# A change to a kernel

A Trainium2 kernel in raw Bass. Each change is traced through the code before it is run; then its result is given, and at the end why.

## The inputs

From the reference program:

~~~python
D_MODEL = 1024
BATCH = 1
SEQ = 512
DEPTH = 2
GRID_W = 64
NA_HEADS = 4
NA_HEAD_DIM = 64
NA_KH = 8
NA_KW = 16
NA_QB = 16
MLA_HEADS = 4
MLA_Q_LORA = 256
MLA_KV_LORA = 128
MLA_NOPE = 64
MLA_ROPE = 32
MLA_V = 64
GQA_HEADS = 8
GQA_KV_HEADS = 2
GQA_HEAD_DIM = 64
N_BRANCHES = 3
FFN_HIDDEN = -(-8 * D_MODEL // (3 * 256)) * 256
Q_BLOCK = 128
ROPE_THETA = 10000.0
AXIAL_THETA = 10000.0
NORM_EPS = 1e-6
N_MOD = 6
DEPTH_2 = 1
CHUNK = 64
EPS = 1e-6
D_A = D_MODEL
CONV_A = 3
D_B = D_MODEL
LRU_HEADS = 16
LRU_BW = D_B // LRU_HEADS
CONV_B = 4
LRU_C = 8.0
D_C = D_MODEL
RWKV_HEAD = 64
RWKV_HEADS = D_C // RWKV_HEAD
R_W = 64
R_A = 64
R_V = 32
R_G = 128
LNX_EPS = RWKV_HEAD * 1e-5
D_FF = 4 * D_MODEL
N_BRANCH = 3
COLS_A = 3 * D_A
COLS_B = 2 * D_B
COLS_GATE = N_BRANCH * D_MODEL
COLS_C = 3 * D_C + R_W + R_A + R_G
N_IN = COLS_A + COLS_B + COLS_GATE + COLS_C
_drawn_inputs = setup_inputs
def setup_inputs(seed=0):
    out = dict(first_inputs(seed))
    for name, value in second_inputs(seed + 1).items():
        if name != "x":
            out[name + "_2"] = value
    return out
def setup_inputs(seed=0):
    import zlib
    import numpy as np
    out = dict(_drawn_inputs(seed))
    spreads = {}
    factors = {'norm_mix_g': 5.019,
     'na_rpb': 4.078,
     'mla_q_norm_g': 8.0,
     'mla_kv_norm_g': 7.279,
     'gqa_q_norm_g': 8.0,
     'gqa_k_norm_g': 8.0,
     'merge_b_2': 8.0,
     'lru_conv_b_2': 8.0,
     'lru_ba_2': 172.362,
     'lru_bi_2': 64.0,
     'rwkv_w2_2': 8.0,
     'rwkv_a0_2': 5.005,
     'rwkv_a2_2': 4.858,
     'rwkv_lnx_g_2': 4.56,
     'rwkv_lnx_b_2': 33.58}
    for name, (base, spread) in spreads.items():
        noise = np.random.default_rng([zlib.crc32(name.encode()), seed]).standard_normal(out[name].shape)
        drawn = base * np.exp(spread * noise) if base else spread * noise
        out[name] = __import__('jax').numpy.asarray(drawn.astype(out[name].dtype))
    for name, factor in factors.items():
        out[name] = (out[name] * factor).astype(out[name].dtype)
    return out
~~~

## The kernel

This version passes the check below. Parts that the changes do not touch are left out, as marked.

~~~python
from contextlib import ExitStack, contextmanager
import numpy as np
import concourse.bass as bass
from concourse import mybir
ALU = mybir.AluOpType
ACT = mybir.ActivationFunctionType
AX_X = mybir.AxisListType.X
F32 = mybir.dt.float32
F32R = mybir.dt.float32r
P = 128
S = 512
D = 1024
KD = D // P
DEPTH = 2
GRID = 64
SKEW = 127 + GRID - 1
FFN = 2816
KF = FFN // P
NMOD = 6
EPS = 1e-6
# ... lines 21 to 31 left out
NA, GQA, MLA, STEPS_ATT = 0, 8, 24, 32
# ... lines 33 to 37 left out
    def add(kind, n, steps, last=True):
# ... lines 39 to 94 left out
R_LAYER = 6
# ... lines 96 to 100 left out
G_LAYER = G_DOWN + 3 * KD
# ... lines 102 to 132 left out
P_GU = P_OUT + KD
P_DOWN = P_GU + 2 * KF
P_LAYER = P_DOWN + KD
# ... lines 136 to 143 left out
    due, after, starts, done = {}, [], {}, 0
# ... lines 145 to 159 left out
        after[n] = max(after[n], after[n - 1])
# ... lines 161 to 182 left out
C_BANK, C_UNIT = 6, 2
CH = 4
RATE = 0.6065306597126334
LNX_EPS = 64e-5
LEVELS = 6
(W_MUK, W_MUV, W_MUR, W_W0, W_A0, W_KK, W_KA, W_RK, W_LG, W_LB, W_CB, W_CW, W_BA, W_BI, W_AP, W_CA, W_MB
 ) = (0, 1, 2, 3, 4, 5, 6, 7, 8, 9, 10, 11, 15, 16, 17, 18, 21)
W_M = 24
X_N1, X_N2, X_FIN, X_MU, X_F1 = 0, 8, 16, 24, 26
# ... lines 192 to 198 left out
ACC, SC, PT, OB, SUM = 0, 2, 4, 6, 7
# ... lines 200 to 202 left out
class Count:
    def __init__(self, const=0, terms=()):
        self.const, self.terms = const, tuple(terms)
    def __add__(self, n):
        return Count(self.const + n, self.terms)
    def __sub__(self, n):
        return self + -n
    def at(self, var, coef):
        return Count(self.const, self.terms + ((var, coef),))
    def half(self):
        assert all(c % 2 == 0 for _, c in self.terms)
        return Count(self.const // 2, ((v, c // 2) for v, c in self.terms))
    def mod(self, n):
        assert all(c % n == 0 for _, c in self.terms)
        return self.const % n
    def value(self):
        out = self.const
        for v, c in self.terms:
            out = v * c + out
        return out
class Steps:
    def __init__(self, eng, sem, per_loop, passed):
        self.passed = passed
        self.eng, self.sem, self.at, self.per_loop = eng, sem, Count(0), per_loop
    def __call__(self, ins):
        ins.then_inc(self.sem, 1)
        self.at = self.at + 1
    def sync(self):
        self.eng.wait_ge(self.sem, self.at.value())
    @contextmanager
    def loop(self, name, n, start=0):
        per = self.per_loop.get(name, 0)
        self.eng.sem_inc(self.passed, 1)
# ... lines 236 to 248 left out
def build(nc, x, c, weights, ada_b, vec1, rpb, vec2_in, vecx_in, tables1, out):
    dram_bias = nc.dram_tensor("bias_rows", (DEPTH * 4 * 15, 127), F32, kind="Internal")
    dram_toeplitz = nc.dram_tensor("bias_toeplitz", (DEPTH * 4, GRID, 15, SKEW), F32, kind="Internal")
    with ExitStack() as ctx:
        def sb(name, shape, dt=F32, into=None):
            return (into or ctx).enter_context(nc.sbuf_tensor(name, shape, dt))
        def sem(name):
            return ctx.enter_context(nc.semaphore(name))
        ps = ctx.enter_context(nc.psum_tensor("ps", [P, 8, S], F32))
        xT = sb("xT", [P, KD, S])
        hR = sb("hR", [P, 2, KD, S], F32R)
        raw = sb("raw", [P, RING, 1024])
        wR = sb("wR", [P, RING, 2, 1024], F32R)
# ... lines 262 to 271 stand in the diff
        region = ExitStack()
        with region:
            mod = sb("mod", [P, DEPTH * NMOD * KD], into=region)
            adab = sb("adab", [P, DEPTH * NMOD * KD], into=region)
            vl = sb("vl", [P, DEPTH * V_LAYER], into=region)
            lvec = sb("lv", [P, V_LAYER], into=region)
# ... lines 278 to 280 left out
            cs = sb("cs", [P, D], into=region)
            with ExitStack() as r:
                oT = sb("oT", [P, 2, 8, S], F32R, into=r)
                with ExitStack() as r2:
# ... lines 285 to 294 left out
                    with ExitStack() as r3:
                        bias = sb("bias", [P, 4, 14, GRID], into=r3)
# ... lines 297 to 306 left out
        passed = sem("passed")
        with ExitStack() as r:
            mR = sb("mR", [P, 2, KD, S], F32R, into=r)
            with ExitStack() as r2:
                vec2 = sb("vec2", [P, KD, W_M], into=r2)
                half2 = sb("half2", [P, KD, W_M], into=r2)
                lev = sb("lev", [P, 2, P], into=r2)
                cm = sb("cm", [P, LEVELS + 4, 64], into=r2)
                omu = sb("omu", [P, KD, 3], into=r2)
                k1 = sb("k1", [P, KD], into=r2)
                sp = sb("sp", [P, 8, KD], into=r2)
# ... lines 318 to 320 left out
                shf = sb("shf", [P, 2, S + 4], into=r2)
# ... lines 322 to 328 left out
                mats = {n: sb("rw_" + n, [P, 2, CH, P], into=r2) for n in ("MT", "GB", "GK", "TT")}
# ... lines 330 to 337 left out
        (s_in2, vec2_ready, sp_abs, sp_exp, sp_w, sp_ln, xw_ready, xw_tanh, xin_ready, shifted, uhi_ready, u_ready, d_ready,
         e_ready, la_ready, lru_ex, lq_ready, lmul_ready, igate_used, agate_used, gelu_used, prep_ready, bn_in, bn_sum, bn_used, kk_floor, k_scaled, r_scaled,
         mat_ready, mat_used, mat_out, mat_in, u_psum, u_sb, sa_psum, sa_sb, st_psum, st_sb, y_psum, y_sb, mean_ready,
         yc_ready, m_done, relu_ready, mlp_ready, xf_ready) = (sem(n) for n in (
# ... lines 342 to 346 left out
        s_in = sem("s_in")
        s_rows = sem("s_rows")
        s_pad = sem("s_pad")
        s_bias = sem("s_bias")
        raw_ready = [sem(f"raw_ready{i}") for i in range(RING)]
        hi_done = sem("hi_done")
        tile_ready = sem("tile_ready")
        tile_used = sem("tile_used")
        ada_used = sem("ada_used")
        cs_tanh = sem("cs_tanh")
        s_c = sem("s_c")
# ... lines 358 to 365 stand in the diff
        p_turned, p_copied = sem("p_turned"), sem("p_copied")
        rope_ready, mla_ready = sem("rope_ready"), sem("mla_ready")
        scores_ready, max_ready, probs_ready = sem("scores_ready"), sem("max_ready"), sem("probs_ready")
        exp_done, pv_done, ot_used = sem("exp_done"), sem("pv_done"), sem("ot_used")
        mg_ready = sem("mg_ready")
        up_tanh = sem("up_tanh")
        act_ready = sem("act_ready")
        vec_done, act_done = sem("vec_done"), sem("act_done")
        fin_ready = sem("fin_ready")
        acc_ready = sem("acc_ready")
        s_out = sem("s_out")
        def evacuated(eng, p):
            eng.wait_ge(bank_free[p.mod(2)], ((p - p.mod(2)).half() + C_BANK + 1).value())
        def mixed(eng, kind, m):
# ... lines 380 to 383 left out
            else:
                eng.wait_ge(part_ready, PARTS * DEPTH + sum(not x[4] for x in MIX[:p + 1]))
# ... lines 386 to 391 left out
        def _(sp):
            sp.dma_start(cs[:], c.broadcast_to([P, D])).then_inc(s_c, 16)
            for r, (what, n) in enumerate(RAW):
                if r == RING:
                    for dst, src in ((xT, x), (adab, ada_b), (vl, vec1), (tab, tables1["axial"]), (vecx, vecx_in),
                                     (tabm, tables1["rope"]), (colmask, tables1["colmask"]), (ident, tables1["ident"]),
                                     (blk, tables1["blk"])):
                        sp.dma_start(dst[:], src).then_inc(s_in, 16)
                if r >= RING:
                    before, number = RAW[r - RING]
                    if before == "mod":
                        sp.wait_ge(ada_used, number + 1)
                    else:
                        sp.wait_ge(tile_ready, number + 1)
# ... lines 406 to 414 stand in the diff
                u, cols, r = g % RING, ring_source(g)[2], RAW_AT["tile", g]
                pool.wait_ge(raw_ready[r % RING], (r // RING + 1) * 16)
                if g >= RING:
                    pool.wait_ge(tile_used, g - RING + 1)
                nc.gpsimd.tensor_copy(wR[:, u, 0, 0:cols], raw[:, r % RING, 0:cols]).then_inc(hi_done, 1)
                pool.wait_ge(hi_done, g + 1)
                nc.gpsimd.tensor_tensor(wR[:, u, 1, 0:cols], raw[:, r % RING, 0:cols], wR[:, u, 0, 0:cols], ALU.subtract
                                        ).then_inc(tile_ready, 1)
        @block.scalar
        def _(act):
# ... lines 425 to 431 left out
            A(ctanh[:], cs[:], ACT.Tanh, scale=0.5).then_inc(cs_tanh, 1)
# ... lines 433 to 439 left out
            def square(src, q):
                act.wait_ge(sq_used, (q + (1 - 2 + C_UNIT)).value())
                A(sq[:, q.mod(2), :], src, ACT.Square).then_inc(sq_ready, 1)
            def root(q, r, width, eps=0):
                act.wait_ge(sq_used, (q + (1 + C_UNIT)).value())
                act.wait_ge(root_used, (r + 1).value())
                A(rt, ps[:, SUM, :], ACT.Sqrt, bias=epsb[:, eps:eps + 1], scale=1.0 / width).then_inc(root_ready, 1)
            logs = []
            def inverse_root(q, r, width, eps=0):
                act.wait_ge(sq_used, (q + (1 + C_UNIT)).value())
                A(rt, ps[:, SUM, :], ACT.Ln, bias=epsb[:, eps:eps + 1], scale=1.0 / width).then_inc(log_ready, 1)
                logs.append(r)
                act.wait_ge(log_ready, len(logs))
                act.wait_ge(root_used, (r + 1).value())
                A(rs, rt, ACT.Exp, scale=-0.5).then_inc(root_ready, 1)
            def round_h(H, shift):
                for k in range(KD):
# ... lines 457 to 464 stand in the diff
            act.wait_ge(s_pad, 2)
            act.wait_ge(vec_done, 3)
            for l in range(DEPTH):
                Q, R, PR, TI = 24 * l, R_LAYER * l, P_LAYER * l, G_LAYER * l
                norm(Count(Q), Count(R), Count(PR - KD))
                round_h(2 * KD * l, SH_M)
                act.wait_ge(s_rows, 32 + 64 * (l + 1))
                for half in range(2):
                    for h in range(4):
                        src = dram_toeplitz.ap()[l * 4 + h, :, 1 - half:15 - half, GRID - 1:127]
                        act.dma_start(bias[64 * half:64 * half + 64, h], src).then_inc(s_bias, 16)
# ... lines 476 to 489 left out
                def evacuate(p):
                    kind, n = PRODS[p][:2]
                    bank = ACC + (PR + p) % 2
                    src, freed = ps[:, bank, :], bank_free[(PR + p) % 2]
# ... lines 494 to 496 left out
                    if kind == "in":
# ... lines 498 to 500 left out
                        scale = 0.125 if n in (0, 1) else 1.0 if gain is None else lvec[:, gain:gain + 1]
                        A(pj[:, n, :], src, ACT.Copy, scale=scale).then_inc(freed, 1)
# ... lines 503 to 506 left out
                    elif kind == "v":
                        A(pj[:, (8, 16)[n], :], src, ACT.Copy).then_inc(freed, 1)
                    else:
# ... lines 510 to 513 left out
                        A(sg[:, j % 2, :], src, ACT.Tanh, scale=0.5).then_inc(freed, 1)
                def roots(t):
# ... lines 516 to 519 left out
                    act.wait_ge(sq_used, q + 1 + C_UNIT)
                    act.wait_ge(root_used, r + 1)
                    if t == 7:
                        A(rt[:, 0:8], ps[:, SUM, 0:8], ACT.Sqrt, bias=epsb[:, 0:1], scale=1.0 / 64)
                        A(rt[:, 8:12], ps[:, SUM, 8:12], ACT.Sqrt, bias=epsb[:, 0:1], scale=1.0 / 256).then_inc(root_ready, 1)
                    else:
                        A(rt[:, 12:36], ps[:, SUM, 12:36], ACT.Sqrt, bias=epsb[:, 0:1], scale=1.0 / 64).then_inc(root_ready, 1)
# ... lines 527 to 530 left out
                for s in range(STEPS_ATT + 1):
# ... lines 532 to 540 left out
                    for h in range(2):
# ... lines 542 to 544 left out
                        scale = (1.0 if s < GQA else
# ... lines 546 to 558 left out
                norm(Count(Q + 16), Count(R + 5), Count(PR + P_OUT))
                round_h(2 * KD * l + KD, SH_F)
                with done.loop("gu", KF // 2) as i:
                    for j in range(2):
                        act.wait_ge(act_ready, Count(j - 2 + C_UNIT + 1 + KF * l).at(i, 2).value())
                        act.wait_ge(tile_used, Count(TI + G_GU + 2 * j + 1).at(i, 4).value())
# ... lines 565 to 595 stand in the diff
                A(dst, ps[:, ACC + p.mod(2), :], func, **kw).then_inc(bank_free[p.mod(2)], 1)
            for j in range(2):
                bank_to(shf[:, j, 3:S + 3], Count(P_B2 + j), Count(G_B2 + j))
            act.wait_ge(xw_ready, 1)
# ... lines 600 to 605 stand in the diff
                b = mix_bank(kind, m)
                mixed(act, kind, m)
                return A(dst, ps[:, ACC + b, :], func, **kw).then_inc(bank_free[b], 1)
            def take_shift(kind, m, slot, dst, mu):
                mixed(act, kind, m)
                A(shf[:, slot, 3:S + 3], ps[:, ACC + mix_bank(kind, m), :], ACT.Copy)
                take(kind, m, dst, scale=omu[:, m, mu:mu + 1])
# ... lines 613 to 617 left out
            def square_k(m):
                act.wait_ge(shifted, 5 * m + 1)
                q = Count(Q0 + 8 + 2 * m)
                act.wait_ge(sq_used, (q + (1 - 2 + C_UNIT)).value())
                A(sq[:, q.mod(2), :], kB[:], ACT.Square, scale=vec2[:, m, W_KK:W_KK + 1]).then_inc(sq_ready, 1)
            def copy(m, what, dst, src):
                act.wait_ge(mat_out, len(COPIES) * m + COPIES.index(what) + 1)
                A(dst, src, ACT.Copy).then_inc(mat_in, 1)
            def root_k(m):
                act.wait_ge(kk_floor, m + 1)
                A(rt, rt, ACT.Ln).then_inc(log_ready, 1)
                logs.append(m)
                act.wait_ge(log_ready, len(logs))
                act.wait_ge(root_used, R0 + 2 + 2 * m)
                A(rs, rt, ACT.Exp, scale=-0.5).then_inc(root_ready, 1)
            take_k(0)
            square_k(0)
            take_v(0)
            for m in range(KD):
                def vec(table, col):
                    return table[:, m, col:col + 1]
# ... lines 639 to 644 stand in the diff
                act.wait_ge(d_ready, m + 1)
                A(e1[:], dB[:], ACT.Exp, scale=-RATE / 2)
                A(e2[:], dB[:], ACT.Exp, scale=RATE / 2).then_inc(e_ready, 1)
                act.wait_ge(shifted, 5 * m + 1)
                take_shift("r", m, 0, rB[:], W_MUR)
# ... lines 650 to 655 left out
                A(uR[:, 0, :], hf, ACT.Copy).then_inc(uhi_ready, 1)
                take("g0", m, sg2[:, 0, :], ACT.Tanh, bias=vec(half2, W_MB), scale=0.5)
                take("wa", m, sg2[:, 1, :], ACT.Tanh, bias=vec(half2, W_BA), scale=0.5)
# ... lines 659 to 661 left out
                A(sg2[:, 1, :], sg2[:, 1, :], ACT.Tanh, scale=-1.0).then_inc(lru_ex, 1)
# ... lines 663 to 692 left out
            with done.loop("mlp", 2) as hh:
                with done.loop("mlp1", 4) as i:
                    for u in range(4):
                        act.wait_ge(mlp_ready, Count(u - 2 + C_UNIT + 1).at(hh, 16).at(i, 4).value())
# ... lines 697 to 700 left out
        def _(pe):
# ... lines 702 to 756 left out
            for l in range(DEPTH):
                Q, R, PR, TI = 24 * l, R_LAYER * l, P_LAYER * l, G_LAYER * l
                H = 2 * KD * l
# ... lines 760 to 805 left out
                def sum_tile(t):
# ... lines 807 to 809 left out
                    src = sq[:, q.mod(2), :]
# ... lines 811 to 910 left out
                pe.sem_inc(passed, 1)
# ... lines 912 to 914 left out
                for u in range(KD):
                    bank = claim(Count(PR + P_DOWN + u))
                    for t in range(3):
                        if u == 0:
                            pe.wait_ge(act_ready, min(8 * t + 8, KF) + C_UNIT + KF * l)
                        slot = need_tile(Count(TI + G_DOWN + 3 * u + t))
                        for k in range(8 * t, min(8 * t + 8, KF)):
                            col = (k - 8 * t) * P
                            if u == KD - 1 and k == KF - 1:
                                first_sums(R_LAYER * (l + 1), 2 * (l + 1))
                                if l == DEPTH - 1:
                                    MM(ps[:, OB, :], ones[:], hf, start=True, stop=False)
                            mm = three_passes(MM, ps[:, bank, :], weight(slot, 0, col), weight(slot, 1, col),
                                              act_f[:, 0, k, :], act_f[:, 1, k, :], k == 0, k == KF - 1)
# ... lines 929 to 935 stand in the diff
                for p, (kind, m, _, slot, last) in enumerate(MIX):
                    t, signal = G_B2 + slot, tile_used if last else part_ready
                    if kind in ("w", "a", "g", "wa", "wi"):
                        lo_, hi_, col, src = {"w": (0, 64, 0, xaR), "a": (64, P, 0, xaR), "g": (0, P, 1, xgR),
                                              "wa": (0, P, 0, uR), "wi": (0, P, 1, uR)}[kind]
# ... lines 941 to 943 left out
                        elif kind == "w" and m == 0:
                            pe.wait_ge(xin_ready, 2)
                        w = [wR[lo_:hi_, slot_, part, col * P:(col + 1) * P] for part in range(2)]
                        three_passes(MM, ps[:, bank, :], w[0], w[1], src[lo_:hi_, 0, :], src[lo_:hi_, 1, :], True, True
# ... lines 948 to 962 left out
            def sum_tile(q, r):
                pe.wait_ge(root_ready, r)
                pe.wait_ge(sq_ready, q + 1)
                MM(ps[:, SUM, :], blk[:], sq[:, q % 2, :], start=True, stop=True).then_inc(sq_used, 1)
# ... lines 967 to 1166 left out
            for hh in range(2):
# ... lines 1168 to 1170 left out
                pe.sem_inc(passed, 1)
# ... lines 1172 to 1174 left out
                for u in range(KD):
                        bank = claim(Count(P_MLP + 24 * hh + 16 + u))
                        for t in range(2):
                            if u == 0:
                                pe.wait_ge(mlp_ready, 8 * t + 8 + C_UNIT + 16 * hh)
                            slot = need_tile(Count(G_MLP + 32 * hh + 16 + 2 * u + t))
                            for k in range(8):
                                if hh and u == KD - 1 and t and k == 7:
                                    first_sums(R1 + 1, 2 * DEPTH + 2)
# ... lines 1184 to 1188 left out
        def _(dve):
            V = nc.vector
            v = Steps(dve, vec_done, STEPS, passed)
            for b in range(2):
                dve.sem_inc(bank_free[b], C_BANK)
            dve.sem_inc(sq_used, C_UNIT)
            dve.sem_inc(root_used, 1)
            dve.sem_inc(mg_ready, 1)
# ... lines 1197 to 1205 stand in the diff
            dve.wait_ge(cs_tanh, 1)
            v(V.tensor_scalar(ctanh[:], ctanh[:], 1.0, 0.5, ALU.add, ALU.mult))
            v.sync()
            v(V.tensor_tensor(cs[:], cs[:], ctanh[:], ALU.mult))
            v.sync()
            def modulate(first, n):
                for j in range(first, first + n):
                    r = RAW_AT["mod", j]
                    dve.wait_ge(raw_ready[r % RING], (r // RING + 1) * 16)
                    dve.sem_inc(passed, 1)
# ... lines 1216 to 1228 left out
            def take_root(r):
                dve.wait_ge(root_ready, (r + 1).value())
            def take_reciprocal(r):
                take_root(r)
                V.reciprocal(rs, rt).then_inc(root_used, 1)
                dve.wait_ge(root_used, (r + 2).value())
            def split(hi, lo, full, signal, n=1):
                v(V.tensor_copy(hi, full))
                v.sync()
                V.tensor_tensor(lo, full, hi, ALU.subtract).then_inc(signal, n)
            def norm(H, scale, shift, inv=None):
                for k in range(KD + 1):
                    if k < KD:
                        if k >= 2:
                            dve.wait_ge(h_ready, H + k - 1)
                        V.scalar_tensor_tensor((tmp, hf)[k % 2], xT[:, k, :], gs[:, scale, k:k + 1], rs if inv is None else inv,
                                               ALU.mult, ALU.mult).then_inc(full_ready, 1)
                    if k == KD - 1:
                        dve.wait_ge(full_ready, H + KD)
                        dve.sem_inc(root_used, 1)
                    if k:
                        dve.wait_ge(h_rounded, H + k)
                        V.scalar_tensor_tensor(hR[:, 1, k - 1, :], (tmp, hf)[(k - 1) % 2], lm[:, shift + k - 1:shift + k], hR[:, 0, k - 1, :],
                                               ALU.add, ALU.subtract).then_inc(h_ready, 1)
            def residual(t, p, m, gate):
                dve.wait_ge(tile_used, (t + 1).value())
                xm = xT[:, m, :]
                V.scalar_tensor_tensor(xm, ps[:, ACC + p.mod(2), :], lm[:, m + gate:m + gate + 1], xm, ALU.mult, ALU.add
                                       ).then_inc(bank_free[p.mod(2)], 1)
            def add_square(q, k):
                dve.wait_ge(sq_ready, (q + (k + 1)).value())
                if k == 1:
                    V.tensor_tensor(tmp, sq[:, q.mod(2), :], sq[:, (q + 1).mod(2), :], ALU.add).then_inc(sq_used, 2)
                elif k > 1:
                    ins = V.tensor_tensor(tmp, sq[:, (q + k).mod(2), :], tmp, ALU.add)
                    ins.then_inc(sq_used, 1)
                if k:
# ... lines 1266 to 1271 stand in the diff
                v(V.tensor_copy(lvec[:], vl[:, l * V_LAYER:(l + 1) * V_LAYER]))
                v.sync()
                take_modulation(l, 0, N_FIRST)
                take_gain(0, SC_M, V_MIX)
                take_root(Count(R))
                norm(H, 0, SH_M)
                dve.wait_ge(s_bias, 128 * l + 128)
                bv = bias[:].rearrange("p h j n -> p (h j) n")
# ... lines 1280 to 1283 left out
                def post(p):
# ... lines 1285 to 1304 left out
                    V.scalar_tensor_tensor(mg[:, 1, m, :], tmp, 0.5, mg[:, 0, m, :], ALU.mult, ALU.subtract).then_inc(mg_ready, 1)
                    dve.wait_ge(mg_ready, KD * l + m + 2)
                def rope(t):
                    evacuated(dve, Count(PR + PIDX["in", t]))
                    dve.sem_inc(passed, 1)
# ... lines 1310 to 1314 left out
                    V.tensor_tensor(pj[:, t, :], pj[:, t, :], hf, ALU.add).then_inc(rope_ready, 1)
# ... lines 1316 to 1391 left out
                def maxima(s):
                    b = s % 4
                    for h in range(2):
                        u, src = 64 * l + 2 * s + h, ps[:, SC + h, :]
# ... lines 1396 to 1402 left out
                        else:
                            scale = (rq[:, (0, 12, 20, 28)[(s - GQA) // 4] + 2 * b + h:][:, 0:1] if s < MLA else rq[:, 8 + b:9 + b])
# ... lines 1405 to 1415 left out
                def outputs(s):
# ... lines 1417 to 1423 left out
                    V.tensor_tensor(lo, ps[:, OB, 0:P], hi, ALU.subtract).then_inc(ot_used, 1)
# ... lines 1425 to 1451 left out
                for k in range(KD):
                    evacuated(dve, Count(PR + P_OUT + k))
                take_root(Count(R + 5))
                norm(H + KD, 1, SH_F)
                dve.wait_ge(h_ready, H + 2 * KD)
                for j in range(KF):
                    t, p = Count(TI + G_GU + 2 * j), Count(PR + P_GU + 2 * j)
                    dve.wait_ge(up_tanh, j + 1 + KF * l)
                    V.scalar_tensor_tensor(tmp, tg[:, j % 2, :], 1.0, ps[:, ACC, :], ALU.add, ALU.mult).then_inc(bank_free[0], 1)
                    evacuated(dve, p)
                    dve.wait_ge(tile_used, (t + 2).value())
                    V.scalar_tensor_tensor(hf, ps[:, ACC + 1, :], 0.5, tmp, ALU.mult, ALU.mult).then_inc(bank_free[1], 1)
                    evacuated(dve, p + 1)
                    split(act_f[:, 0, j, :], act_f[:, 1, j, :], hf, act_ready)
# ... lines 1466 to 1475 stand in the diff
                            dve.wait_ge(sq_used, q + C_UNIT - 1)
                            V.tensor_tensor(sum_, sq[:, j, :], sum_, ALU.add).then_inc(sq_used, 1)
                    dve.wait_ge(sq_used, Q + 24 + 2 * k + 2 + C_UNIT)
                    if k == KD - 2:
# ... lines 1480 to 1489 stand in the diff
            TT, TS, STT = V.tensor_tensor, V.tensor_scalar, V.scalar_tensor_tensor
            dve.sem_inc(m_done, 1)
            dve.sem_inc(mlp_ready, C_UNIT)
            v(V.tensor_tensor(gs[:, 0, :], vecx[:, X_N1:X_N1 + KD], vecx[:, X_F1:X_F1 + KD], ALU.mult))
# ... lines 1494 to 1505 stand in the diff
            v(V.memset(mats["TT"][64:P, :, :, 0:64], 0.0))
            v(STT(sp[:, 0, :], vec2[:, :, W_AP], -1.0, vec2[:, :, W_AP], ALU.mult, ALU.max))
            v.sync()
# ... lines 1509 to 1534 stand in the diff
                STT(dst, tmp, mu, shf[:, j, 3:S + 3], ALU.mult, ALU.add).then_inc(signal, 1)
                dve.wait_ge(signal, count.value())
            for j, dst in enumerate((kB, vB)):
                evacuated(dve, Count(P_B2 + j))
                shift(dst[:], j, vecx[:, X_MU + j:X_MU + j + 1], xw_ready, Count(j + 1))
            dve.wait_ge(xw_tanh, 2)
            dve.wait_ge(xw_ready, 2)
            v(TS(vB[:], vB[:], 1.0, 0.5, ALU.add, ALU.mult))
            v(V.tensor_copy(hf, kB[:]))
            v.sync()
            split(xaR[:, 0, :], xaR[:, 1, :], hf, xin_ready)
            split(xgR[:, 0, :], xgR[:, 1, :], vB[:], xin_ready)
# ... lines 1547 to 1556 stand in the diff
                return ins.then_inc(mat_used, 1) if signal else v(ins)
            def of_heads(bank):
                return ps[:, bank:bank + 2, 0:256].rearrange("p h (a n) -> p h a n", n=64)
            def four_banks(first, h_step):
                flat = ps[:, 2:6, :].rearrange("p b n -> p (b n)")[:, first:first + 2 * h_step]
                return flat.rearrange("p (h n) -> p h n", h=2)[:, :, 0:256].rearrange("p h (a n) -> p h a n", n=64)
            def heads_mask(n):
                return cm[:, n, :].unsqueeze(1).unsqueeze(1).broadcast_to([P, 2, CH, 64])
            def eight(ap):
                return ap.rearrange("p h a n -> p (h a) n")
            def whole_mask(m, what, n):
                src = ps[:, 5:7, :].rearrange("p h (a n) -> p (h a) n", n=P)
                masked(m, what, eight(mats[what][:]), src, lev[:, n, :].unsqueeze(1).broadcast_to([P, 8, P]))
            def shift_in(kind, m, slot, dst, mu):
                mix_freed(dve, kind, m)
                STT(dst, shf[:, slot, 2:S + 2], vec2[:, m, mu:mu + 1], dst, ALU.mult, ALU.add).then_inc(shifted, 1)
            def centre(m):
                dve.wait_ge(mean_ready, m + 1)
                dve.wait_ge(y_sb, m + 1)
                STT(yB[:], ps[:, 6, :], -1.0 / 64, yB[:], ALU.mult, ALU.add).then_inc(yc_ready, 1)
            def floor_k(m):
                dve.wait_ge(sq_used, (Count(Q0 + 8 + 2 * m) + (1 + C_UNIT)).value())
                TS(rt, ps[:, SUM, :], 1e-24, None, ALU.max).then_inc(kk_floor, 1)
            def finish(m):
# ... lines 1581 to 1584 left out
                dve.sem_inc(root_used, 1)
# ... lines 1586 to 1598 left out
                STT(mR[:, 1, m, :], msum[:], 0.5, mR[:, 0, m, :], ALU.mult, ALU.subtract).then_inc(m_done, 1)
# ... lines 1600 to 1602 left out
            for m in range(KD):
# ... lines 1604 to 1649 left out
                STT(bnB[:], rB[:], vec(vec2, W_RK), kB[:], ALU.mult, ALU.mult).then_inc(bn_in, 1)
                mix_freed(dve, "xb", m)
                for lv in range(1, LEVELS):
# ... lines 1653 to 1658 left out
                    elif lv == 2:
                        v(STT(hf, shf[:, 1, 2:S + 2], vec(vec2, W_CW + 2), hf, ALU.mult, ALU.add))
                        v.sync()
                        STT(hf, shf[:, 1, 3:S + 3], vec(vec2, W_CW + 3), hf, ALU.mult, ALU.add).then_inc(shifted, 1)
# ... lines 1663 to 1669 left out
                    if lv < LEVELS - 1:
                        dve.wait_ge(mat_ready, len(RW) * m + RW.index("T%d" % lv) + 1)
                        both = tt[:].rearrange("p t h a n -> p t h (a n)")
                        src = ps[:, 2:5, :].rearrange("p b n -> p (b n)").rearrange("p (t c n) -> p t c n", t=2, c=3)
                        TT(both, src[:, :, 0:3:2, :], both, ALU.add).then_inc(mat_used, 1)
                    else:
                        dve.wait_ge(mat_ready, len(RW) * m + RW.index("T11") + 1)
                        first = lambda h, n: (tt[n:n + 64, 0, h].rearrange("p a n -> p (a n)"), ps[n:n + 64, 2, 0:256])
                        v(TT(first(0, 0)[0], first(0, 64)[1], first(0, 64)[0], ALU.add))
                        TT(first(1, 0)[0], first(1, 0)[1], first(1, 0)[0], ALU.add).then_inc(mat_used, 1)
                        dve.wait_ge(mat_ready, len(RW) * m + RW.index("T%d" % lv) + 1)
                        full, src = mats["TT"], four_banks(768, 512)
                        v(TT(full[0:64, :, :, 0:64], src[0:64], tt[0:64, 1], ALU.add))
                        TT(full[64:P, :, :, 64:P], src[64:P], tt[64:P, 1], ALU.add).then_inc(mat_used, 1)
                    if lv == 1:
                        v(TT(decay[:, 0:CH - 1], e1[:, 0:CH - 1, P], e2[:, 1:CH, 0], ALU.mult))
                        dve.wait_ge(bn_in, m + 1)
                        TT(ch(kB[:]), ch(kB[:]), e2[:, :, 1:P + 1], ALU.mult).then_inc(k_scaled, 1)
                    elif lv == 2:
                        dve.wait_ge(uhi_ready, m + 1)
                        TT(uR[:, 1, :], hf, uR[:, 0, :], ALU.subtract).then_inc(u_ready, 1)
                        TT(ch(rB[:]), ch(rB[:]), e1[:, :, 1:P + 1], ALU.mult).then_inc(r_scaled, 1)
# ... lines 1692 to 1697 stand in the diff
                    TS(sg2[:, 1, :], sg2[:, 1, :], 1.0, col(sp, 6), ALU.add, ALU.mult).then_inc(la_ready, 1)
                    dve.wait_ge(u_ready, m + 1)
                    STT(hf, sg2[:, 2, :], 1.0, hf, ALU.add, ALU.mult).then_inc(igate_used, 1)
                    dve.wait_ge(igate_used, m + 1)
                def lru_scale():
                    dve.wait_ge(lru_ex, m + 1)
                    v(TT(tmp, sg2[:, 3, :], sg2[:, 3, :], ALU.mult))
                    v.sync()
                    STT(sg2[:, 1, :], tmp, 1.0, sg2[:, 1, :], ALU.add, ALU.mult).then_inc(lq_ready, 1)
                def lru_scan():
# ... lines 1708 to 1710 left out
                    v(STT(hf, hf, 0.5, sg2[:, 1, :], ALU.mult, ALU.mult))
# ... lines 1712 to 1715 left out
                    TT(hf, tmp, yB[:], ALU.mult).then_inc(gelu_used, 1)
                    dve.wait_ge(gelu_used, m + 1)
                def conv_in():
# ... lines 1719 to 1721 left out
                    STT(shf[:, 0, 3:S + 3], msum[:], 1.0, ps[:, ACC + b, :], ALU.mult, ALU.mult).then_inc(bank_free[b], 1)
                    mix_freed(dve, "xa", m)
                    v(TS(conv, shf[:, 0, 1:S + 1], vec(vec2, W_CA), None, ALU.mult))
                    v.sync()
                    v(STT(conv, shf[:, 0, 2:S + 2], vec(vec2, W_CA + 1), conv, ALU.mult, ALU.add))
                    v.sync()
                    STT(conv, shf[:, 0, 3:S + 3], vec(vec2, W_CA + 2), conv, ALU.mult, ALU.add).then_inc(shifted, 1)
                    dve.wait_ge(shifted, 5 * m + 5)
                def conv_out():
                    mixed(dve, "ba", m)
                    b = mix_bank("ba", m)
                    TT(conv, conv, ps[:, ACC + b, :], ALU.mult).then_inc(bank_free[b], 1)
                    mix_freed(dve, "ba", m)
# ... lines 1735 to 1740 stand in the diff
                    new, old = state[:, (cc + 1) % 2, :], state[:, cc % 2, :]
                    f = decay[:, cc:cc + 1]
                    if cc:
                        v(TS(olds[:], old, f, None, ALU.mult))
                        v.sync()
                    dve.wait_ge(st_psum, 3 * m + cc + 1)
                    if cc:
                        STT(new, ps[:, 6, 0:64], f, olds[:], ALU.mult, ALU.add).then_inc(st_sb, 1)
                    else:
                        TS(new, ps[:, 6, 0:64], f, None, ALU.mult).then_inc(st_sb, 1)
# ... lines 1751 to 1763 left out
            def plain_residual(t, p, m_):
                dve.wait_ge(tile_used, (t + 1).value())
                xm = xT[:, bass.ds(m_, 1), :].rearrange("p a n -> p (a n)") if not isinstance(m_, int) else xT[:, m_, :]
                TT(xm, ps[:, ACC + p.mod(2), :], xm, ALU.add).then_inc(bank_free[p.mod(2)], 1)
# ... lines 1768 to 1777 left out
            dve.wait_ge(h_ready, H0 + 2 * KD)
            for hh in range(2):
                with v.loop("mlp1", 4) as i:
                    for u in range(4):
                        p = Count(P_MLP + u).at(hh, 24).at(i, 4)
                        dve.wait_ge(relu_ready, Count(u + 1).at(hh, 16).at(i, 4).value())
                        TT(hf, relu[:, u % 2, :], ps[:, ACC + u % 2, :], ALU.mult).then_inc(bank_free[u % 2], 1)
# ... lines 1785 to 1787 left out
                        dve.wait_ge(mlp_ready, Count(u + 1 + C_UNIT).at(hh, 16).at(i, 4).value())
# ... lines 1789 to 1858 left out
def constants(np):
# ... lines 1860 to 1871 left out
    levels = [(i >> (lv + 1) == j >> (lv + 1)) & (i >> lv & 1 == 1) & (j >> lv & 1 == 0) for lv in range(LEVELS + 1)]
    levels = np.stack(levels + [levels[0].T, i < j, i <= j], 1)
    named = {"levels": levels, "axial": axial, "rope": rope, "colmask": mask, "ident": np.eye(P), "blk": half[:, None] == half[None]}
    return {k: v.astype(np.float32) for k, v in named.items()}
def kernel(**inputs):
# ... lines 1877 to 1890 left out
    vec2 = np.stack([columns(v) for v in per_tile], 2)
    vecx = np.concatenate([columns(v) for v in (a["norm1_g_2"][0], a["norm2_g_2"][0], a["final_g_2"], mu[3 * D:], a["final_norm_g"])], 1)
# ... lines 1893 to 1897 left out
    tables = constants(np)
# ... lines 1899 to 1908 left out
~~~

## The check

Each version is built for the chip and then run in the instruction-level simulator with its race detector on. The run must end, and the outputs must be finite and agree with the reference within bounds. A version can fail by a data race, a semaphore race, a deadlock, NaN or inf, wrong values, a read of memory that it has not written, or a refusal by the build. The simulator fills memory that was never written with NaN and refuses most reads of bytes that still belong to an earlier tile.

## Change 1, to the kernel above

~~~diff
--- before.py
+++ after.py
@@ -262,10 +262,11 @@
         ident = sb("ident", [P, P])
         ones = sb("ones", [P, P])
         blk = sb("blk", [P, P])
-        epsb = sb("epsb", [P, 4])
+        epsb = sb("epsb", [P, 6])
         sq = sb("sq", [P, 2, S])
         work = sb("work", [P, 4, S])
         vecx = sb("vecx", [P, W_X])
+        f1sq = sb("f1sq", [P, KD])
         lm = sb("lm", [P, NMOD * KD])
         gs = sb("gs", [P, 2, KD])
         rt, rs, tmp, hf = (work[:, i, :] for i in range(4))
@@ -358,8 +359,8 @@
         bank_free = [sem("bank_free0"), sem("bank_free1")]
         part_ready = sem("part_ready")
         sq_ready, sq_used = sem("sq_ready"), sem("sq_used")
-        root_ready, root_used, log_ready, var_ready = (
-            sem(n) for n in ("root_ready", "root_used", "log_ready", "var_ready"))
+        root_ready, root_used, log_ready, gain_squared = (
+            sem(n) for n in ("root_ready", "root_used", "log_ready", "gain_squared"))
         h_ready, full_ready, h_rounded = sem("h_ready"), sem("full_ready"), sem("h_rounded")
         lat_ready = sem("lat_ready")
         vt_turned, vt_copied = sem("vt_turned"), sem("vt_copied")
@@ -406,9 +407,10 @@
                 tile, col, cols = (n, 0, 1024) if what == "mod" else ring_source(n)
                 source = weights[tile if what == "mod" else N_ADA + tile, :, col:col + cols]
                 sp.dma_start(raw[:, r % RING, 0:cols], source).then_inc(raw_ready[r % RING], 16)
-            sp.wait_ge(fin_ready, KD)
-            sp.dma_start(out, xT[:]).then_inc(s_out, 16)
-            sp.wait_ge(s_out, 16)
+            for k in range(0, KD, 2):
+                sp.wait_ge(fin_ready, k + 2)
+                sp.dma_start(out[:, k:k + 2, :], xT[:, k:k + 2, :]).then_inc(s_out, 16)
+            sp.wait_ge(s_out, 16 * (KD // 2))
         @block.gpsimd
         def _(pool):
             for g in range(G_USED):
@@ -457,8 +459,12 @@
                     full = (tmp, hf)[k % 2]
                     act.wait_ge(full_ready, H + k + 1)
                     A(hR[:, 0, k, :], full, ACT.Identity, bias=lm[:, shift + k:shift + k + 1]).then_inc(h_rounded, 1)
+            def logarithm():
+                A(epsb[:, 4:5], epsb[:, 0:1], ACT.Ln)
             def norm(q, r, p):
                 for k in range(KD):
+                    if k == KD - 1:
+                        logarithm()
                     evacuated(act, p + k)
                     square(xT[:, k, :], q + k)
                 inverse_root(q + (KD - 1), r, D)
@@ -565,31 +571,26 @@
                         A(tg[:, j, :], ps[:, ACC, :], ACT.Tanh, scale=0.5).then_inc(up_tanh, 1)
             Q0, R0, H0 = 24 * DEPTH + KD, R_LAYER * DEPTH + 1, 2 * KD * DEPTH
             for k in range(KD):
-                q = Count(Q0 - KD + 2 * k)
+                if k == KD - 1:
+                    logarithm()
                 evacuated(act, Count(P_B2 - KD + k))
-                square(xT[:, k, :], q)
-                act.wait_ge(sq_used, (q + C_UNIT).value())
-                A(sq[:, 1, :], xT[:, k, :], ACT.Square, scale=vecx[:, X_F1 + k:X_F1 + k + 1]).then_inc(sq_ready, 1)
+                act.wait_ge(sq_used, Q0 - KD + 2 * k - 1 + C_UNIT)
+                A(sq[:, 0, :], xT[:, k, :], ACT.Square).then_inc(sq_ready, 2)
             act.wait_ge(sq_used, Q0 + KD + C_UNIT)
             act.wait_ge(root_used, R0)
-            A(rt, ps[:, SUM, :], ACT.Ln, bias=epsb[:, 0:1], scale=1.0 / D).then_inc(log_ready, 1)
-            logs.append(R0 - 1)
+            A(rt, ps[:, OB, :], ACT.Ln, bias=epsb[:, 3:4], scale=1.0 / D).then_inc(log_ready, 1)
+            A(rs, ps[:, SUM, :], ACT.Ln, bias=epsb[:, 0:1], scale=1.0 / D).then_inc(log_ready, 1)
+            logs.extend((R0 - 1, R0))
             act.wait_ge(log_ready, len(logs))
-            A(tmp, rt, ACT.Exp, scale=-1.0).then_inc(var_ready, 1)
-            A(rs, rt, ACT.Exp, scale=-0.5).then_inc(root_ready, 1)
-            act.wait_ge(var_ready, 2)
-            A(hf, hf, ACT.Ln, bias=epsb[:, 0:1], scale=1.0 / D).then_inc(log_ready, 1)
-            logs.append(R0)
-            act.wait_ge(log_ready, len(logs))
-            A(tmp, hf, ACT.Exp, scale=-0.5).then_inc(root_ready, 1)
-            round_h(H0, 0)
-            for dst, src in ((vec2[:], vec2_in), (lev[:], tables1["levels"][:, LEVELS + 2:LEVELS + 4, :]),
-                             (cm[0:64], tables1["levels"][0:64, :, 0:64]), (cm[64:P], tables1["levels"][64:P, :, 64:P])):
-                act.dma_start(dst, src).then_inc(s_in2, 16)
-            act.wait_ge(sp_abs, 1)
-            A(sp[:, 1, :], sp[:, 0, :], ACT.Exp, scale=-1.0).then_inc(sp_exp, 1)
-            act.wait_ge(sp_w, 1)
-            A(sp[:, 3, :], sp[:, 2, :], ACT.Ln).then_inc(sp_ln, 1)
+            A(rt, rt, ACT.Exp, scale=-0.5).then_inc(root_ready, 1)
+            A(rs, rs, ACT.Exp, scale=-0.5).then_inc(root_ready, 1)
+            tables = ((vec2[:], vec2_in), (lev[:], tables1["levels"][:, LEVELS + 2:LEVELS + 4, :]),
+                      (cm[0:64], tables1["levels"][0:64, :, 0:64]), (cm[64:P], tables1["levels"][64:P, :, 64:P]))
+            for k in range(KD):
+                act.wait_ge(full_ready, H0 + k + 1)
+                A(hR[:, 0, k, :], (tmp, hf)[k % 2], ACT.Identity, bias=lm[:, k:k + 1]).then_inc(h_rounded, 1)
+                if k < len(tables):
+                    act.dma_start(*tables[k]).then_inc(s_in2, 16)
             def bank_to(dst, p, t=None, func=ACT.Copy, **kw):
                 if t is not None:
                     act.wait_ge(tile_used, (t + 1).value())
@@ -600,6 +601,8 @@
             A(kB[0:64, :], kB[0:64, :], ACT.Tanh).then_inc(xw_tanh, 1)
             act.wait_ge(xw_ready, 2)
             A(vB[:], vB[:], ACT.Tanh, scale=0.5).then_inc(xw_tanh, 1)
+            act.wait_ge(sp_abs, 1)
+            A(sp[:, 1, :], sp[:, 0, :], ACT.Exp, scale=-1.0).then_inc(sp_exp, 1)
             act.wait_ge(xin_ready, 2)
             act.wait_ge(vec2_ready, 1)
             def take(kind, m, dst, func=ACT.Copy, **kw):
@@ -639,6 +642,9 @@
                 flat = lambda ap: ap.rearrange("p a n -> p (a n)")
                 take("w", m, e1[:, :, 0:P], ACT.Tanh, bias=vec(half2, W_W0), scale=0.5)
                 take("a", m, aB[:], ACT.Tanh, bias=vec(half2, W_A0), scale=0.5)
+                if m == 0:
+                    act.wait_ge(sp_w, 1)
+                    A(sp[:, 3, :], sp[:, 2, :], ACT.Ln).then_inc(sp_ln, 1)
                 root_k(m)
                 act.wait_ge(m_done, m + 1)
                 take("g", m, gB[:])
@@ -929,7 +935,9 @@
                         mm.then_inc(tile_used, 1)
             Q0, R0, H0 = 24 * DEPTH + KD, R_LAYER * DEPTH + 1, 2 * KD * DEPTH
             for j, bank in enumerate((SUM, OB)):
-                pe.wait_ge(sq_ready, Q0 + KD - 1 + j)
+                pe.wait_ge(sq_ready, Q0 + KD)
+                if j:
+                    pe.wait_ge(gain_squared, KD)
                 MM(ps[:, bank, :], ones[:], sq[:, j, :], start=False, stop=True).then_inc(sq_used, 1)
             pair_of_products((G_B2, G_B2 + 1), P_B2, H0)
             def mix_dense():
@@ -1197,9 +1205,9 @@
             dve.sem_inc(act_ready, C_UNIT)
             V.memset(rows[:], 0.0).then_inc(s_pad, 1)
             v(V.memset(ones[:], 1.0))
-            for j, e in enumerate((EPS, 0.0, LNX_EPS)):
+            for j, e in enumerate((EPS, 0.0, LNX_EPS, EPS * EPS)):
                 ins = V.memset(epsb[:, j:j + 1], e)
-                if j < 2:
+                if j < 3:
                     v(ins)
                 else:
                     ins.then_inc(s_pad, 1)
@@ -1266,6 +1274,9 @@
                     dve.wait_ge(sq_used, (q + (k + 1 + C_UNIT)).value())
                 if k == KD - 2:
                     dve.sem_inc(acc_ready, 1)
+            v(V.tensor_tensor(f1sq[:], vecx[:, X_F1:X_F1 + KD], vecx[:, X_F1:X_F1 + KD], ALU.mult))
+            v.sync()
+            v(V.tensor_scalar(f1sq[:], f1sq[:], EPS, None, ALU.add))
             for l in range(DEPTH):
                 Q, R, PR, TI = 24 * l, R_LAYER * l, P_LAYER * l, G_LAYER * l
                 H = 2 * KD * l
@@ -1466,10 +1477,17 @@
                     dve.wait_ge(act_ready, j + 1 + C_UNIT + KF * l)
                     if l == 0:
                         rows_done = modulate(rows_done, DUE["gu", j])
+                def square_gain(k):
+                    evacuated(dve, Count(PR + P_DOWN + k))
+                    V.scalar_tensor_tensor(sq[:, 1, :], xT[:, k, :], f1sq[:, k:k + 1], xT[:, k, :], ALU.mult, ALU.mult
+                                           ).then_inc(gain_squared, 1)
                 def add_both(k):
                     for j, sum_ in enumerate((tmp, hf)):
                         q = Q + 24 + 2 * k + j
-                        dve.wait_ge(sq_ready, q + 1)
+                        if j:
+                            dve.wait_ge(gain_squared, k + 1)
+                        else:
+                            dve.wait_ge(sq_ready, q + 1)
                         if k == 0:
                             V.tensor_copy(sum_, sq[:, j, :]).then_inc(sq_used, 1)
                         else:
@@ -1480,10 +1498,12 @@
                         dve.sem_inc(acc_ready, 1)
                 for u in range(KD):
                     residual(Count(TI + G_DOWN + 3 * u + 2), Count(PR + P_DOWN + u), u, G_F)
-                    if u < KD - 1 and l < DEPTH - 1:
+                    if l == DEPTH - 1:
+                        square_gain(u)
+                        if u < KD - 1:
+                            add_both(u)
+                    elif u < KD - 1:
                         add_square(Count(Q + 24), u)
-                    elif u < KD - 1:
-                        add_both(u)
                 for k in range(KD):
                     evacuated(dve, Count(PR + P_DOWN + k))
             Q0, R0, H0 = 24 * DEPTH + KD, R_LAYER * DEPTH + 1, 2 * KD * DEPTH
@@ -1494,12 +1514,13 @@
             v(V.tensor_copy(gs[:, 1, :], vecx[:, X_N2:X_N2 + KD]))
             v(V.memset(lm[:, 0:KD], 0.0))
             v.sync()
-            dve.wait_ge(var_ready, 1)
-            TT(hf, ps[:, OB, :], tmp, ALU.mult).then_inc(var_ready, 1)
-            take_root(Count(R0))
-            v(TT(rt, rs, tmp, ALU.mult))
+            dve.wait_ge(root_ready, R0)
+            norm(H0, 0, 0, rt)
+            dve.wait_ge(root_ready, R0 + 1)
+            first_root = mats["GK"][:].rearrange("p h a n -> p (h a n)")[:, 0:S]
+            v(V.tensor_copy(first_root, rs))
             v.sync()
-            norm(H0, 0, 0, rt)
+            dve.sem_inc(root_used, 1)
             dve.wait_ge(s_in2, 64)
             v(TS(half2[:], vec2[:], 0.5, None, ALU.mult))
             v(TS(omu[:], vec2[:, :, 0:3], -1.0, 1.0, ALU.mult, ALU.add))
@@ -1509,26 +1530,6 @@
             V.tensor_scalar(k1[:], half2[:, :, W_KA], -1.0, 1.0, ALU.mult, ALU.add).then_inc(sp_abs, 1)
             v(V.memset(shf[:, :, 0:3], 0.0))
             v(V.memset(dB[:, :, 0:1], 0.0))
-            dve.wait_ge(sp_exp, 1)
-            V.tensor_scalar(sp[:, 2, :], sp[:, 1, :], 1.0, None, ALU.add).then_inc(sp_w, 1)
-            dve.wait_ge(sp_ln, 1)
-            dve.wait_ge(sp_w, 1)
-            v(TS(sp[:, 4, :], sp[:, 2, :], 1.0, None, ALU.subtract))
-            v.sync()
-            v(TS(sp[:, 5, :], sp[:, 4, :], 0.0, None, ALU.is_equal))
-            v.sync()
-            v(TT(sp[:, 4, :], sp[:, 4, :], sp[:, 5, :], ALU.add))
-            v(TT(sp[:, 3, :], sp[:, 3, :], sp[:, 5, :], ALU.add))
-            v.sync()
-            v(V.reciprocal(sp[:, 4, :], sp[:, 4, :]))
-            v(TT(sp[:, 3, :], sp[:, 3, :], sp[:, 1, :], ALU.mult))
-            v.sync()
-            v(TT(sp[:, 3, :], sp[:, 3, :], sp[:, 4, :], ALU.mult))
-            v.sync()
-            v(STT(sp[:, 6, :], vec2[:, :, W_AP], 0.0, sp[:, 3, :], ALU.max, ALU.add))
-            v.sync()
-            v(TS(sp[:, 6, :], sp[:, 6, :], -4.0, None, ALU.mult))
-            v.sync()
             def shift(dst, j, mu, signal, count):
                 v(TT(tmp, shf[:, j, 2:S + 2], shf[:, j, 3:S + 3], ALU.subtract))
                 v.sync()
@@ -1547,10 +1548,27 @@
             dve.wait_ge(xin_ready, 2)
             v.sync()
             dve.sem_inc(vec2_ready, 1)
-            for k in range(KD):
-                v(STT(xT[:, k, :], xT[:, k, :], vecx[:, X_F1 + k:X_F1 + k + 1], rs, ALU.mult, ALU.mult))
-            v.sync()
-            dve.sem_inc(root_used, 1)
+            dve.wait_ge(sp_exp, 1)
+            V.tensor_scalar(sp[:, 2, :], sp[:, 1, :], 1.0, None, ALU.add).then_inc(sp_w, 1)
+            def decay_rate():
+                dve.wait_ge(sp_ln, 1)
+                dve.wait_ge(sp_w, 1)
+                v(TS(sp[:, 4, :], sp[:, 2, :], 1.0, None, ALU.subtract))
+                v.sync()
+                v(TS(sp[:, 5, :], sp[:, 4, :], 0.0, None, ALU.is_equal))
+                v.sync()
+                v(TT(sp[:, 4, :], sp[:, 4, :], sp[:, 5, :], ALU.add))
+                v(TT(sp[:, 3, :], sp[:, 3, :], sp[:, 5, :], ALU.add))
+                v.sync()
+                v(V.reciprocal(sp[:, 4, :], sp[:, 4, :]))
+                v(TT(sp[:, 3, :], sp[:, 3, :], sp[:, 1, :], ALU.mult))
+                v.sync()
+                v(TT(sp[:, 3, :], sp[:, 3, :], sp[:, 4, :], ALU.mult))
+                v.sync()
+                v(STT(sp[:, 6, :], vec2[:, :, W_AP], 0.0, sp[:, 3, :], ALU.max, ALU.add))
+                v.sync()
+                v(TS(sp[:, 6, :], sp[:, 6, :], -4.0, None, ALU.mult))
+                v.sync()
             def masked(m, what, dst, src, mask, signal=True):
                 dve.wait_ge(mat_ready, len(RW) * m + RW.index(what) + 1)
                 ins = TT(dst, src, mask, ALU.mult)
@@ -1692,6 +1710,9 @@
                     elif lv == 3:
                         dve.wait_ge(bn_sum, m + 1)
                         TT(bnB[:], vB[:], ps[:, SUM, :], ALU.mult).then_inc(bn_used, 1)
+                    if m == 0 and lv < LEVELS - 1:
+                        for k in (2 * lv - 2, 2 * lv - 1):
+                            v(STT(xT[:, k, :], xT[:, k, :], vecx[:, X_F1 + k:X_F1 + k + 1], first_root, ALU.mult, ALU.mult))
                     dve.wait_ge(mat_used, len(RW) * m + RW.index("T%d" % lv) + 1)
                 def lru_gate():
                     mix_freed(dve, "wi", m)
@@ -1735,6 +1756,8 @@
                     mix_freed(dve, "g0", m)
                     STT(msum[:], sg2[:, 0, :], 1.0, conv, ALU.add, ALU.mult).then_inc(agate_used, 1)
                     dve.wait_ge(agate_used, m + 1)
+                if m == 0:
+                    decay_rate()
                 lru_gate()
                 lru_scale()
                 for cc in range(CH - 1):
~~~

### Trace

1. Hunks in order.
- `epsb` widens from 4 to 6 columns; `f1sq` [P, 8] is added (32 bytes per partition).
- `var_ready` becomes `gain_squared`.
- The output DMA splits into four column pairs gated on `fin_ready`.
- ACT gets `logarithm()`, writing `epsb[:, 4:5]`.
- The closing squares become ACT into `sq[:, 0]` (+2) and DVE into `sq[:, 1]`.
- Both roots come from banks OB and SUM into `rt`, `rs`.
- Table DMAs interleave with the rounding.
- The `sp` Exp and Ln move later.
- PE waits change for the two last sum matmuls.
- The memset list gains EPS*EPS; `f1sq` is computed.
- DVE gets `square_gain` and a changed `add_both`.
- The norm uses `rt`; `rs` is copied into `mats["GK"]`.
- `decay_rate` moves into m == 0; scaling of `xT` moves into levels 1 to 4.

2. Constants. `vec_done` now counts ones 1, EPS 2, 0.0 3, LNX_EPS 4; column 3 signals `s_pad`. ACT waits `s_pad` 2 and `vec_done` 3. Could column 2 be unfinished? Its memset precedes the one that signals `s_pad` 2, and VectorE is strict FIFO by the Trainium skill's PSUM page. Later DVE signals also cover it before LayerNorm. Column 4 is written by ACT and never read; column 5 is untouched.

3. `logarithm()` reads `epsb[:, 0:1]` after those waits; ln(1e-6) = -13.8 is finite. It does not increment `log_ready`, so `logs` stays in step. Repeated writes to column 4 are separated by ACT signals and the returning `sq_used` waits.

4. `f1sq`: product, `v.sync()`, then add EPS, then the `v.sync()` after the `lvec` copy. Is `vecx` loaded? The DVE's `s_in` wait is in omitted lines; `vl`, sent on the same semaphore, is read right after, and that semaphore cannot distinguish partial arrivals safely unless waited in full. The wait value itself is not visible.

5. Algebra. With A = mean(x²F²) and V = mean(x²), the second norm of x·F·(V+eps)^-½ gives x·F·(A + eps·(V+eps))^-½. That equals the mean of x²(F²+eps) plus eps², exactly the OB sum with bias column 3. `gs[:, 0]` holds N1·F1, so `norm(H0, 0, 0, rt)` is right. The remaining `rs` is (V+eps)^-½.

6. Squares, last layer: Q = 24, Q0 = 56, base q = 48. Before them `sq_used` is 2+48 = 50. ACT waits 49+2k.
- k=0: 49, so q=46, the last slot-0 entry, is used.
- k=1: 51, reached when DVE copied `sq[:, 0]` of k=0.
- k=7: 63, reached after k=6, j=0.

`sq_ready` becomes 50+2k, DVE needs 49+2k, and the PE needs 64 at the end: met. All hold.

7. `square_gain(k)` writes `sq[:, 1]`. At k=0, could q=47 still be read? `take_root(R + 5)` follows ACT's `inverse_root`, which waited `sq_used` for 47+3 = 50. At k≥1, `add_both(k-1)` ends with a wait for 52+2(k-1), both reads done. Its own `xT` input was just written by `residual`, and `evacuated(... P_DOWN + k)` waits that instruction's `bank_free`. The read waits `gain_squared` k+1; the PE waits 8 for the last one. Legal too: two SBUF tensors starting at partition 0 and a [P, 1] scalar.

8. The last matmuls bring `sq_used` to 50+14+2 = 66 = `Q0 + KD + C_UNIT`, ACT's wait. `hf`'s partial sum covers k=0..6 and enters OB with `start=True`; `sq[:, 1]` of k=7 is added by `start=False`. `acc_ready` still rises at k=6, after both sums are visible. No cycle appears.

9. Roots. `root_used` before is 1+12 = 13 = R0, so `rt` and `rs` are free. Both Ln results are awaited by `log_ready`. Exp signals `root_ready` 13, then 14. DVE waits 13 for `rt`, 14 for `rs`. Do new matmuls overwrite SUM or OB while ACT reads? Both PSUM reads precede the first Exp, and the products need `h_ready`, downstream of 13. `norm` raises `root_used` to 14, the copy to 15; `root_k(0)` waits R0+2 = 15. The copy is synced before its increment.

10. Removed `var_ready` waits: ACT no longer writes `tmp` or `hf`. DVE overwrites them in `norm` after 13, which follows the PE's reads through 66.

11. Table DMAs now start after `full_ready` H0+1 rather than after eight. Destinations reuse old region bytes. PE reads of `act_f` end before 66; DVE's uses of `vl`, `mod` and `lvec` precede `norm`. DMA destinations are not touched by the rounding instructions. All four completions are waited as `s_in2` 64, before `vec2` is used.

12. Softplus. DVE sends `sp_abs`, does both shifts, waits `xw_tanh` 2; ACT does both Tanh, then waits `sp_abs`, sends `sp_exp`, and only then waits `xin_ready`. DVE later waits `sp_exp` and sends `sp_w`. ACT's Ln comes after the m=0 takes of w and a, before `root_k(0)`; `decay_rate()` waits `sp_ln` and `sp_w`, then runs its synced chain before `lru_gate()`, whose `col(sp, 6)` is the printed first use. No circular wait shows.

13. `first_root` is the first 512 of GK's 1024 contiguous fp32 columns. Deferred scaling: lv=1 does k 0,1; lv=2 does 2,3; lv=3 does 4,5; lv=4 does 6,7. All eight are done once, and `xT` is next needed by `plain_residual`. Does anything overwrite GK before the end of lv=4? The `whole_mask` call is in omitted lines. If GK is the scaled r-by-k product, as the names suggest, it needs `r_scaled`, signalled only at the end of lv=2. A GK mask at lv 3 or 4 would leave finite wrong values in `first_root` for the scalings still to come; one at lv 5 or later comes after them. Scaling is guarded by `lv < LEVELS - 1`, leaving lv=5 out, but the omitted call decides.

14. Does the earlier write to GK hit live old bytes? It follows `root_ready` 14 and the norm, like the nearby TT memset; region readers are finished by step 11.

15. Output: pairs wait `fin_ready` 2, 4, 6, 8, and `s_out` 64 awaits all four DMAs. The pairs are correct if the final loop signals one column at a time in ascending order; that loop is omitted.

16. Weighing: every counted wait matches, and the rewritten root agrees algebraically. The riskiest new access is `first_root` in GK through lv=4; the visible support is `lv < LEVELS - 1` together with `r_scaled` arriving only at lv=2, not full closure. Secondary is the order of `fin_ready`. No fault follows from printed lines, so the forecast is that the version passes; wrong values would be the likeliest alternative.

Verdict before the run: it passes the check (chance of passing: 80 in 100).

### Result

The version failed with a data race.

~~~text
RaceCondition: Single-core race (core 0)
READ(shf) without proper synchronization with prior op WRITE(shf) which is DVE instruction #1452, but this READ is only synchronized with DVE instructions through #1450.
Prior Instruction I-23179 : DVE Memset out=[dt.float32@shf_set:[[1032, 128], [516, 2], [1, 3]]] mode=Const constant=0  update:S[vec_done]++1
Current Instruction I-23182 : DVE TensorTensor wait:S[bank_free0]>=141 out=[dt.float32@work_set+1024:[[2048, 128], [1, 512]]] in=[dt.float32@shf_set+2:[[1032, 128], [1, 512]], dt.float32@shf_set+3:[[1032, 128], [1, 512]]] op=AluOpType.subtract  update:S[vec_done]++1
~~~

## Trying a fix

The reader is the first subtract of `shift`, which takes `shf[:, j, 2:S + 2]` for j = 0. Its element 2 was zeroed by `v(V.memset(shf[:, :, 0:3], 0.0))`, DVE instruction #1452, while the reader is synchronized only through #1450. Its wait on `bank_free0` for 141 shows that ACT filled columns 3 onward; it says nothing of the memset. Formerly the `v.sync()` calls of the softplus chain stood between the two. The change moved that chain into `decay_rate` and left none. The repair has to supply a completion wait after the memsets and before the first `shift`; one there serves both slots and `dB`. The deferred `xT` scaling has a similar gap: its reads of `first_root` have no `v.sync()` before `mats["GK"]` is overwritten, likely at a later level.

~~~diff
--- before.py
+++ after.py
@@ -1531,4 +1531,5 @@
             v(V.memset(shf[:, :, 0:3], 0.0))
             v(V.memset(dB[:, :, 0:1], 0.0))
+            v.sync()
             def shift(dst, j, mu, signal, count):
                 v(TT(tmp, shf[:, j, 2:S + 2], shf[:, j, 3:S + 3], ALU.subtract))
@@ -1714,4 +1715,5 @@
                         for k in (2 * lv - 2, 2 * lv - 1):
                             v(STT(xT[:, k, :], xT[:, k, :], vecx[:, X_F1 + k:X_F1 + k + 1], first_root, ALU.mult, ALU.mult))
+                        v.sync()
                     dve.wait_ge(mat_used, len(RW) * m + RW.index("T%d" % lv) + 1)
                 def lru_gate():
~~~

The first wait covers both memsets through `vec_done`, so `shift` reads finished zeros. The second completes each pair of scalings before the DVE goes on. Both wait only for earlier DVE instructions and raise no semaphore, so no count moves and no cycle can arise. The remaining risk is a second fault hidden so far, chiefly a GK mask before the end of level 4 or the order of `fin_ready`; both rest on omitted lines, and a pass is likelier. Chance of passing: 80 in 100.

The patched version passed the check.

The run confirms that a `v.sync()` between the memsets and the first `shift` cures the reported race; the patched version was not run on a chip. It gives up nothing of the change, and the softplus chain stays in `decay_rate`. The `v.sync()` after the scalings was not tested alone. That these reads have no sync before the GK overwrite is a guess at left-out lines, so this wait may be more order than needed.

## Why change 1 failed

A DVE read needs a completion wait that covers the earlier DVE write, or an explicit drain, even on one queue; the code's own `v.sync()` calls follow that rule. Before the change, the one after `v(TS(sp[:, 4, :], ...))` waited for every `vec_done` increment so far.

Harm on a chip is not run and unclear. The Trainium skill's VectorE page says DRAIN does not make a same-engine read-after-write safe, but also that one intervening DVE op removed the staleness in its measured cases. The `dB` memset is such an op here; that case is not measured.

The trace in hindsight. Step 12 went wrong. It followed the moved block through `sp_abs`, `sp_exp`, `sp_w` and `sp_ln`, checking only for circular waits and the first use of `col(sp, 6)`. The two memsets directly above the removal and `shf[:, j, 2:S + 2]` directly below it showed a write and a read with no wait that covers the write left between them. Step 1 did not list the removed waits, and step 16's "every counted wait matches" passed over a wait that was gone. Its "No fault follows from printed lines" was false, since this fault does.

Step 13 left open an overwrite of GK. The patched version still keeps `first_root` there and passed, so that suspicion did not come true in the simulator. Step 13 asked only when GK is overwritten, not whether the reads of `first_root` have completed by then. The reported race does not involve the wait added there.

To carry over. When a block is moved away on VectorE, list each completion wait that leaves with it and check every DVE write above that those waits covered, small memsets included, against the first overlapping access below. A wait on another engine's semaphore covers the DVE write only if the increment waited for is itself ordered after that write's completion, directly or through other waits.
